# A change to a kernel

A Trainium2 kernel in Tile for eight cores. Each change is traced through the code before it is run; then its result is given, and at the end why.

## The inputs

From the reference program:

~~~python
D_MODEL = 2048
BATCH = 1
SEQ = 256
DEPTH = 2
HEAD_DIM = 128
N_RET_HEADS = D_MODEL // (2 * HEAD_DIM)
N_NA_HEADS = D_MODEL // (2 * HEAD_DIM)
N_DIFF_HEADS = D_MODEL // (2 * HEAD_DIM)
N_X_HEADS = 4
X_HEAD_DIM = 128
N_MEM = 256
GRID_W = 64
NA_WIN_ROWS = 8
NA_WIN_COLS = 16
RET_CHUNK = 128
ATTN_BLOCK = 128
FFN_HIDDEN = -((-8 * D_MODEL) // (3 * 256)) * 256
RMS_EPS = 1e-6
kernel_name = "hybrid_retention_na_diffattn_encoder"
~~~

The reference program's inputs, by name, type and shape, before any split over the cores:

~~~text
x: bfloat16 [1, 256, 2048]
mem: bfloat16 [1, 256, 2048]
norm_mix_g: bfloat16 [2, 2048]
norm_xattn_g: bfloat16 [2, 2048]
norm_mem_g: bfloat16 [2, 2048]
norm_ffn_g: bfloat16 [2, 2048]
w_in_ab: bfloat16 [1, 2048, 7168]
ret_decay_fwd: bfloat16 [1, 8]
ret_decay_bwd: bfloat16 [1, 8]
ret_out_g: bfloat16 [1, 128]
na_q_g: bfloat16 [1, 128]
na_k_g: bfloat16 [1, 128]
na_rpb: bfloat16 [1, 8, 15, 31]
w_out_ab: bfloat16 [1, 2048, 2048]
w_in_c: bfloat16 [1, 2048, 6144]
diff_q_g: bfloat16 [1, 128]
diff_k_g: bfloat16 [1, 128]
lambda_q1: bfloat16 [1, 128]
lambda_k1: bfloat16 [1, 128]
lambda_q2: bfloat16 [1, 128]
lambda_k2: bfloat16 [1, 128]
diff_out_g: bfloat16 [1, 256]
w_out_c: bfloat16 [1, 2048, 2048]
w_xq: bfloat16 [2, 2048, 512]
w_xkv: bfloat16 [2, 2048, 1024]
w_xo: bfloat16 [2, 512, 2048]
xq_g: bfloat16 [2, 128]
xk_g: bfloat16 [2, 128]
w_ffn_in: bfloat16 [2, 2048, 11264]
w_ffn_out: bfloat16 [2, 5632, 2048]
~~~

## The kernel

This version passes the check below. Parts that the changes do not touch are left out, as marked.

~~~python
import math
import numpy as np
import concourse.bass as bass
from concourse import mybir
BF = mybir.dt.bfloat16
F16 = mybir.dt.float16
F32 = mybir.dt.float32
AF = mybir.ActivationFunctionType
OP = mybir.AluOpType
AX = mybir.AxisListType
GROUPS = [list(range(8))]
ALL = ("core_a", "core_b", "hbm")
EPS = 1e-6
D = 2048
SC = 128 ** -0.5
LAM_INIT = 0.8 - 0.6 * math.exp(-0.3)
def input_shard_spec():
    return {
        "na_rpb": (None, ALL, None, None),
        "ret_decay_fwd": (None, ALL),
        "ret_decay_bwd": (None, ALL),
        "w_out_ab": (None, None, ALL),
        "w_out_c": (None, None, ALL),
        "w_xq": (None, None, ("core_a", "core_b")),
        "w_xkv": (None, None, ALL),
        "w_xo": (None, None, ALL),
        "w_ffn_out": (None, None, ALL),
    }
def kernel(tc, ins, outs):
# ... lines 30 to 32 left out
    with es:
        wp = es.enter_context(tc.sbuf_pool(name="wp", bufs=1))
        cp = es.enter_context(tc.sbuf_pool(name="cp", bufs=1))
        ap_ = es.enter_context(tc.sbuf_pool(name="ap", bufs=1))
        tp = es.enter_context(tc.sbuf_pool(name="tp", bufs=2))
        t1p = es.enter_context(tc.sbuf_pool(name="t1p", bufs=9))
        pa = es.enter_context(tc.psum_pool(name="pa", bufs=3))
        pt = es.enter_context(tc.psum_pool(name="pt", bufs=5))
        _body(tc, nc, ins, outs, wp, cp, ap_, tp, t1p, pa, pt)
LAT = 170.0
class Model:
    def __init__(self):
        self.free = {"pe": 0.0, "act": 0.0, "dve": 0.0, "pool": 0.0}
        self.ready = {}
        self.used = {}
        self.floor = {}
        self.fin = 0.0
    def at(self, ap, eng):
        t, e = self.ready.get(ap.tensor.name, (0.0, eng))
        return t if e == eng else t + LAT
    def run(self, eng, name, args, kw):
        aps = [a for a in list(args) + list(kw.values()) if hasattr(a, "tensor") and hasattr(a, "shape")]
# ... lines 55 to 57 left out
        acc = kw.get("accum_out")
        reads = [a for a in aps if a is not out and a is not acc]
        size = lambda a: math.prod(a.shape[1:])
        n = max(size(a) for a in ([out] + reads[:1] if name.startswith("reduce") else [out]))
        if eng == "pe":
            four = name == "matmul" and reads[0].dtype == F32
            cost = max(n, 64) * 0.512 * (4 if four else 2 if reads[0].dtype == F32 else 1)
        elif eng == "act":
            cost = 100 + 0.85 * n + (100 if acc is not None else 0)
        elif eng == "dve":
            cost = 66 + 1.05 * n
        else:
            cost = 100 + 2.0 * n
        t = max([self.free[eng], self.floor.get(out.tensor.name, 0.0) + LAT] + [self.at(a, eng) for a in reads])
# ... lines 72 to 81 left out
    def exchange(self, pairs):
        t = self.free["pool"] + 700
        res = []
        for dst, src, _ in pairs:
            t = max(t, self.at(src, "pool") + 100)
            t += 2.85 * math.prod(src.shape[1:]) * (4 if src.dtype == F32 else 2)
            self.ready[dst.tensor.name] = (t + 350, "dma")
            res.append(t + 350 + LAT)
        self.free["pool"] = t + 1170
        self.fin = max(self.fin, res[-1])
        return res
class Engine:
    def __init__(self, real, key, model):
        self._real, self._key, self._model = real, key, model
    def __getattr__(self, name):
        f = getattr(self._real, name)
        if "dma" in name or not (
            name in ("matmul", "transpose", "activation", "iota", "reciprocal", "memset")
            or name.startswith(("tensor_", "scalar_tensor", "reduce_"))
        ):
            return f
        def call(*args, **kw):
            r = f(*args, **kw)
            self._model.run(self._key, name, args, kw)
            return r
        return call
class Slots:
    def __init__(self, pool, n, model):
        self.pool, self.n, self.model, self.names = pool, n, model, []
    def tile(self, shape, dt, **kw):
        t = self.pool.tile(shape, dt, **kw)
        name = t[:].tensor.name
        if len(self.names) >= self.n:
            self.model.floor[name] = self.model.used.get(self.names[-self.n], 0.0)
        self.names.append(name)
        return t
def _body(tc, nc, ins, outs, wp, cp, ap_, tp, t1p, pa, pt):
    M = Model()
    V, S, P = Engine(nc.vector, "dve", M), Engine(nc.scalar, "act", M), Engine(nc.gpsimd, "pool", M)
    SY, PE = nc.sync, Engine(nc.tensor, "pe", M)
    pa, pt, t1p = Slots(pa, 3, M), Slots(pt, 5, M), Slots(t1p, 9, M)
# ... lines 123 to 128 left out
    def wload(out, in_, depth=3):
        d = SY.dma_start(out=out, in_=in_)
        if len(loads) >= depth:
            tc.add_manual_dep(
# ... lines 133 to 137 left out
        if gate:
            tc.add_manual_dep(
# ... lines 140 to 145 left out
    def acc(n=256):
        return pa.tile([128, n], F32, name="acc")
    def psm(shape, dt=F32):
        return pt.tile(shape, dt, name="psm")
    def tmp(shape, dt, name):
        if shape[-1] == 1 or shape == [128, 2]:
            return tp.tile(shape, dt, name=name)
        return t1p.tile(shape, dt, name=name, tag="t1")
    yb = wp.tile([128, 22528], BF, name="yb", tag="w_fi")
    hbs = [ap_.tile([128, 6144], BF, name=f"hb{t}", tag=f"hall{t}") for t in range(2)]
# ... lines 156 to 170 left out
    cst = cp.tile([128, 320], F32, name="cst")
    SY.dma_start(out=cst[:], in_=cst_d[:, :])
    xt = [yb[:, t * 2048:(t + 1) * 2048] for t in range(2)]
    graw = cp.tile([32, 256], BF, name="graw")
# ... lines 175 to 186 left out
    identb = cp.tile([128, 128], BF, name="identb")
    V.tensor_copy(identb[:], ident)
    identh = cp.tile([128, 128], F16, name="identh")
    V.tensor_copy(identh[:], ident)
    maskb = cp.tile([128, 64], BF, name="maskb")
    V.tensor_copy(maskb[:], cst[:, 256:320])
    j2b = cp.tile([128, 128], BF, name="j2b")
    V.tensor_copy(j2b[:], cst[:, 128:256])
    ones = cp.tile([128, 128], F32, name="ones")
    V.memset(ones[:], 1.0)
    ones128 = cp.tile([128, 128], F32, name="ones128")
    V.memset(ones128[:], 1.0 / 128)
    eps = cp.tile([128, 1], F32, name="eps")
    V.memset(eps[:], EPS)
    hg = cp.tile([16, 128], BF, name="hg")
# ... lines 202 to 206 left out
    traw = cp.tile([128, 2, 4, 64], BF, name="traw")
# ... lines 208 to 212 left out
    dec = cp.tile([128, 2], BF, name="dec")
    P.dma_start(out=dec[:, 0:1], in_=bass.AP(ins["ret_decay_fwd"], 0, [[0, 128], [1, 1]]))
    P.dma_start(out=dec[:, 1:2], in_=bass.AP(ins["ret_decay_bwd"], 0, [[0, 128], [1, 1]]))
    slope = cp.tile([128, 1], F32, name="slope")
# ... lines 217 to 224 left out
    w_ab = wp.tile([128, 8, 2, 7, 128], BF, name="w_ab", tag="w_in")
    w_ab_v = ins["w_in_ab"][0].rearrange("(r p i) (t h c) -> t p r i h c", p=128, i=2, t=7, h=8)
    def load_ab(t):
        for i in range(2):
            wload(w_ab[:, :, i, t, :], w_ab_v[t][:, :, i, bass.ds(pid_s, 1), :].rearrange("p r h c -> p r (h c)"))
    load_ab(5)
    load_ab(4)
    class Ev:
        def __init__(self, t=None):
            self.t = t
            self.val = None
        def set(self, val=None, t=None):
            self.t = M.fin if t is None else t
            self.val = val
    def now():
        return M.free["pe"]
    def W(wait):
        return M.fin if wait else 0.0
    def drive(chains):
        live = [[p, k, g, 0.0, None, 0.0] for k, (p, g) in enumerate(chains)]
        while live:
# ... lines 246 to 264 left out
            try:
# ... lines 266 to 269 left out
                if isinstance(r, Ev):
                    best[4] = r
                else:
                    best[3] = r
            except StopIteration:
                live.remove(best)
            best[5] = M.fin
    def after(op, prev):
        tc.add_manual_dep(
            op.ins,
            prev.ins.name,
            mybir.DependencyInfo(mybir.DependencyClass.NoSync, mybir.DependencyReason.DATA),
            reason="order",
        )
    def rstd_rows(ms, tag):
        ln = tmp([128, 2], F32, "rs_ln")
        S.activation(ln[:], ms, AF.Ln, bias=eps[:], scale=1.0 / D)
        rc = ap_.tile([128, 2], F32, name="rc_" + tag)
# ... lines 288 to 294 left out
        rb = ap_.tile([128, 256], F32, name="rb_" + tag, tag="rb2", bufs=2)
# ... lines 296 to 300 left out
    def softmax_a(src, dt, name, n=128, scale=None, sm=None):
        nm = tmp([128, 1], F32, "sm_nm")
        V.reduce_max(nm[0:n, :], src, axis=AX.X, negate=True)
        if scale is not None:
            V.tensor_tensor(nm[0:n, :], nm[0:n, :], scale, OP.mult)
        p = tmp([128, 256], dt, name)
        if sm is None:
            sm = tmp([128, 1], F32, "sm_s")[:]
        kw = {} if scale is None else {"scale": scale}
        S.activation(p[0:n, :], src, AF.Exp, bias=nm[0:n, :], accum_out=sm[0:n, :], **kw)
        return p, sm
    def softmax_b(sm, n=128):
        ri = tmp([128, 1], F32, "sm_r")
        V.reciprocal(ri[0:n, :], sm[0:n, :])
        return ri
    def softmax(src, dt, name, n=128, scale=None):
        p, sm = softmax_a(src, dt, name, n, scale)
        return p, softmax_b(sm, n)
    def diag(ri, dt, n=128):
        dg = tmp([128, 128], dt, "sm_dg")
        V.tensor_scalar(dg[0:n, 0:n], cst[0:n, 0:n], ri[0:n], None, OP.mult)
        return dg
    def exchange(pairs):
        times = M.exchange(pairs)
        with tc.collective(replica_groups=GROUPS, shared_outs=[d for d, _, _ in pairs], sems=len(pairs)) as cc:
            incs = []
            for (dst, src, pat), sem in zip(pairs, cc.sems):
                incs.append(cc.remote_dma_broadcast_einops(dst, src, remote_sem=sem, repeat=pat))
            for (dst, src, pat), sem, inc in zip(pairs, cc.sems, incs):
                cc.wait_inc(sem, inc, acquire=[dst])
        return times
    def split_send(dst_hi, dst_lo, src):
        S.activation(dst_hi, src, AF.Copy)
        V.tensor_tensor(dst_lo, src, dst_hi, OP.subtract)
    AI = [(r, i) for r in range(8) for i in range(2)]
    TS = [slice(0, 128), slice(128, 256)]
    G_RET, G_NQ, G_NK, G_DQ, G_DK = 0, 1, 2, 3, 4
# ... lines 338 to 340 left out
    mt = [
        wp.tile([128, 2048], BF, name="mt0", tag="w_fo", bufs=3),
        ap_.tile([128, 2048], BF, name="mt1", tag="kvm"),
# ... lines 344 to 346 left out
    w_kv = [wp.tile([128, 8, 2, 128], BF, name=f"w_kv{l}", tag="w_fo", bufs=3) for l in range(2)]
    for l in range(2):
        wload(w_kv[l][:], ins["w_xkv"][l].rearrange("(r p i) c -> p r i c", p=128, i=2))
    xo_raw = ap_.tile([128, 2, 256], BF, name="xo_raw", tag="xs", bufs=2)
    SY.dma_start(out=xo_raw[:], in_=ins["x"][0][:, bass.ds(pid_s * 256, 256)].rearrange("(t p) c -> p t c", p=128))
    w_oab = wp.tile([128, 16, 256], BF, name="w_oab")
    for a in range(0, 16, 8):
        wload(w_oab[:, a:a + 8, :], ins["w_out_ab"][0][a * 128:(a + 8) * 128].rearrange("(a p) c -> p a c", p=128))
    def load_x(l):
        w_xq = wp.tile([128, 8, 2, 128], BF, name=f"w_xq{l}", tag="w_xq")
        w_xo = wp.tile([128, 4, 256], BF, name=f"w_xo{l}", tag="w_xo")
        wload(w_xq[:], ins["w_xq"][l].rearrange("(r p i) c -> p r i c", p=128, i=2))
        wload(w_xo[:], ins["w_xo"][l].rearrange("(h p) c -> p h c", p=128))
        return w_xq, w_xo
    w_x = load_x(0)
    def load_ffn_in(l):
        w = wp.tile([128, 8, 2, 1408], BF, name=f"w_fi{l}", tag="w_fi")
        v = ins["w_ffn_in"][l].rearrange("(r p i) (t h c) -> t p r i h c", p=128, i=2, t=2, h=8)
        for r in range(8):
            gsrc = v[0][:, r, :, bass.ds(pid_s, 1), :].rearrange("p i h c -> p i (h c)")
            usrc = v[1][:, r, :, bass.ds(pid_s, 1), :].rearrange("p i h c -> p i (h c)")
            wload(w[:, r, :, 0:704], gsrc, 2 + l)
            wload(w[:, r, :, 768:1408], usrc[:, :, 0:640], 2 + l)
            wload(w[:, r, :, 704:768], usrc[:, :, 640:704], 2 + l)
        return w
    def load_ffn_out(l):
        ws = []
        for r in range(8):
            if r < 3:
                w = wp.tile([128, 6, 256], BF, name=f"w_fo{l}", tag="w_fo", bufs=3)
            elif r == 7:
                w = ap_.tile([128, 6, 256], BF, name=f"w_fo{l}_{r}", tag="kvm")
            else:
                if r % 2 == 1:
                    w2 = ap_.tile([128, 2, 6, 256], BF, name=f"w_fo{l}_{r}", tag=("oan", "oar")[r // 2 - 1])
                w = w2[:, 1 - r % 2]
            wload(w[:, 0:5, :], ins["w_ffn_out"][l][r * 704:r * 704 + 640].rearrange("(c p) n -> p c n", p=128))
            wload(w[0:64, 5, :], ins["w_ffn_out"][l][r * 704 + 640:r * 704 + 704])
            ws.append(w)
        return ws
    w_fi = load_ffn_in(0)
    xhl = [ap_.tile([128, 4096], BF, name=f"xhl{t}", tag=f"xa{t}") for t in range(2)]
    xh, xl = [z[:].rearrange("p (r i f) -> p r i f", r=8, i=2) for z in xhl]
    hgT = cp.tile([128, 16], F32, name="hgT")
    sgT = cp.tile([128, 16], F32, name="sgT")
    kfT = cp.tile([128, 2], F32, name="kfT")
    ogT = cp.tile([128, 2], F32, name="ogT")
    gT = cp.tile([128, 2, 32], F32, name="gT")
    sel = cp.tile([128, 64], F32, name="sel")
    dmat = cp.tile([128, 2, 256], F32, name="dmat")
    ali = cp.tile([128, 2, 256], BF, name="ali")
    nlam = cp.tile([128, 1], F32, name="nlam")
    am = ap_.tile([128, 2, 256], F32, name="am")
    xres0 = ap_.tile([128, 2, 256], F32, name="xres0", tag="xres", bufs=2)
    oan = ap_.tile([128, 2, 8, 2, 128], F16, name="oan", tag="oan")
    oar = ap_.tile([128, 2, 8, 2, 128], F16, name="oar", tag="oar")
    E = {}
    def ev(k):
        return E.setdefault(k, Ev())
    def x_chain():
        ms = ap_.tile([128, 2], F32, name="ms_x0")
        junk = yb[:, 20480:22528]
        def gains(n):
            for i in range(2):
                g_ps = psm([128, 32], BF)
                PE.transpose(g_ps[:, 0:n], graw[0:n, i::2], identb[0:n, 0:n])
                V.tensor_copy(gT[:, i, 0:n], g_ps[:, 0:n])
# ... lines 414 to 439 left out
    PROJ = [(5, "nk", 8600), (4, "nq", 11600), (6, "nv", 14600), (1, "rk", 17600), (0, "rq", 20500), (3, "rg", 23500), (2, "rv", 26500)]
    def proj_chain():
        for t, name, arrive in PROJ:
            yield Ev(arrive)
            ps = acc()
            if name in ("nv", "rv"):
                for kb in range(2):
                    for k, (r, i) in enumerate(AI):
# ... lines 448 to 452 left out
                        if k % 4 == 3:
                            yield W(0)
            else:
                for k, (r, i) in enumerate(AI):
                    if name == "nk":
# ... lines 458 to 463 left out
    def evac(name, scale=None):
# ... lines 465 to 468 left out
        if name in ("nv", "rv"):
            v = ap_.tile([128, 2, 128], F32, name=name)
            for kb in range(2):
                S.activation(v[:, kb, :], ps[:, kb * 128:(kb + 1) * 128], AF.Copy, scale=rc[:, kb:kb + 1])
            return v
        q = (tmp if name in ("nk", "nq", "rg") else lambda a, b, c: ap_.tile(a, b, name=c))([128, 256], F32, name)
        if scale is None:
            V.tensor_tensor(q[:], ps[:], rb[:], OP.mult)
        else:
            V.scalar_tensor_tensor(q[:], ps[:], scale, rb[:], OP.mult, OP.mult)
        return q
    def headnorm(src, gcol, out):
        sq = tmp([128, 256], F32, "hn_sq")
        S.activation(sq[:], src, AF.Square)
        yield W(1)
        ss = psm([128, 256])
        PE.matmul(ss[:], ones128[:], sq[:], start=True, stop=True)
        r = tmp([128, 256], F32, "hn_r")
        S.activation(r[:], ss[:], AF.Ln, bias=eps[:])
        S.activation(r[:], r[:], AF.Exp, scale=-0.5)
        V.scalar_tensor_tensor(out, src, gcol, r[:], OP.mult, OP.mult)
    def na_norm(name, g):
        q = yield from evac(name)
        out = ap_.tile([128, 256], F32, name=name + "n")
        yield from headnorm(q[:], g, out[:])
        ev(name + "n").set(out)
    def val_chain(name):
        v = yield from evac(name)
        ev(name + "n").set(v)
    osn = ap_.tile([128, 2, 2, 128], F16, name="osn")
    def na_attn(h):
        for k in ("nkn", "nqn", "nvn"):
            yield ev(k)
        nkn, nqn, nv = [ev(k).val for k in ("nkn", "nqn", "nvn")]
        lp = psm([128, 4, 64])
        PE.matmul(lp[:], j2b[:], traw[:, h, :, :], start=True, stop=False)
        PE.matmul(lp[:], identb[:], maskb[:].unsqueeze(1).to_broadcast([128, 4, 64]), start=False, stop=False)
        PE.matmul(lp[:], nqn[:, h * 128:(h + 1) * 128], nkn[:], start=False, stop=True)
        p_, ri = softmax(lp[:].rearrange("p a b -> p (a b)"), F32, "na_p")
        dg = diag(ri, F32)
        yield W(1)
        tps = psm([128, 2, 128])
        for kb in range(2):
            PE.matmul(tps[:, kb, :], p_[:, kb * 128:(kb + 1) * 128], dg[:], start=True, stop=True)
        pts = tmp([128, 2, 128], F32, "na_pt")
        V.tensor_copy(pts[:], tps[:])
        yield W(1)
        on_ps = psm([128, 128])
        for kb in range(2):
            PE.matmul(on_ps[:], nv[:, kb, :], pts[:, kb, :], start=kb == 0, stop=kb == 1)
        split_send(osn[:, h, 0, :], osn[:, h, 1, :], on_ps[:])
        exchange([(oan[:, h], osn[:, h], "R p l f -> S p R l f")])
        ev(("na", h)).set()
    def dec_chain():
        yield Ev(19500)
        dmn = cp.tile([128, 2], F32, name="dmn")
        V.tensor_scalar(dmn[:], dec[:], 0.0, None, OP.min)
        dmx = cp.tile([128, 2], F32, name="dmx")
        V.tensor_scalar(dmx[:], dec[:], 0.0, None, OP.max)
        dab = cp.tile([128, 2], F32, name="dab")
        V.tensor_tensor(dab[:], dmn[:], dmx[:], OP.subtract)
        nslope = cp.tile([128, 1], F32, name="nslope")
        V.tensor_scalar(nslope[:], slope[:], -1.0, None, OP.mult)
        yield W(1)
        dex = cp.tile([128, 2], F32, name="dex")
        S.activation(dex[:], dab[:], AF.Exp)
        dln = cp.tile([128, 2], F32, name="dln")
        S.activation(dln[:], dex[:], AF.Ln, bias=ones[:, 0:1])
        yield W(1)
        lg = cp.tile([128, 2], F32, name="lg")
        V.tensor_tensor(lg[:], dmn[:], dln[:], OP.subtract)
        nlg = cp.tile([128, 2], F32, name="nlg")
        V.tensor_scalar(nlg[:], lg[:], -1.0, None, OP.mult)
        nio = yb[:, 4096:5120].bitcast(F32).rearrange("p (t d) -> p t d", t=2)
        P.iota(nio, [[-128, 2], [1, 256]], base=0, channel_multiplier=-1, allow_small_or_imprecise_dtypes=True)
        de = yb[:, 5120:6144].bitcast(F32).rearrange("p (t d) -> p t d", t=2)
        P.tensor_scalar(de, nio, 0.0, lg[:, 0:1], OP.max, OP.mult)
        de2 = yb[:, 6144:7168].bitcast(F32).rearrange("p (t d) -> p t d", t=2)
        P.tensor_scalar(de2, nio, 0.0, nlg[:, 1:2], OP.min, OP.mult)
        P.tensor_tensor(de, de, de2, OP.add)
        yield W(1)
        S.activation(dmat[:], de, AF.Exp)
        P.tensor_scalar(de2, nio, nslope[:], None, OP.mult)
        yield W(1)
        V.scalar_tensor_tensor(ali[:], nio, slope[:], de2, OP.mult, OP.min)
        lpr = cp.tile([128, 2], F32, name="lpr")
        V.tensor_tensor(lpr[:, 0:1], hgT[:, 11:12], hgT[:, 12:13], OP.mult)
        V.tensor_tensor(lpr[:, 1:2], hgT[:, 13:14], hgT[:, 14:15], OP.mult)
        ev("dmat").set()
        yield W(1)
        l_ps = psm([128, 2])
        PE.matmul(l_ps[:], ones[:], lpr[:], start=True, stop=True)
        lex = cp.tile([128, 2], F32, name="lex")
        S.activation(lex[:], l_ps[:], AF.Exp)
        V.tensor_tensor(nlam[:], lex[:, 1:2], lex[:, 0:1], OP.subtract)
        V.tensor_scalar(nlam[:], nlam[:], -LAM_INIT, None, OP.add)
        yield W(0)
    def ret_scores():
        rk = yield from evac("rk", SC)
        rq = yield from evac("rq")
        yield W(1)
        yield ev("dmat")
        for kb in range(2):
            sp = psm([128, 256])
            PE.matmul(sp[:], rk[:, kb * 128:(kb + 1) * 128], rq[:], start=True, stop=True)
            V.tensor_tensor(am[:, kb, :], sp[:], dmat[:, kb, :], OP.mult)
        ev("am").set()
    def ret_gate():
        rg = yield from evac("rg")
        ge = ap_.tile([128, 256], F32, name="ge")
        S.activation(ge[:], rg[:], AF.Exp, scale=-1.0)
        yield W(1)
        V.tensor_scalar(ge[:], ge[:], 1e30, None, OP.min)
        yield W(1)
        S.activation(ge[:], ge[:], AF.Ln, bias=ones[:, 0:1])
        S.activation(ge[:], ge[:], AF.Exp, scale=-1.0)
        yield W(1)
        V.scalar_tensor_tensor(ge[:], ge[:], hgT[:, G_RET:G_RET + 1], rg[:], OP.mult, OP.mult)
        ev("ge").set(ge)
    def ret_attn(h):
        for k in ("am", "ge", "rvn"):
            yield ev(k)
        if h == 0:
            E["osr"] = ap_.tile([128, 2, 2, 128], F16, name="osr", tag="rk")
        osr = E["osr"]
        ge, rv = ev("ge").val, ev("rvn").val
        hs = slice(h * 128, (h + 1) * 128)
        or_ps = psm([128, 128])
        for kb in range(2):
            PE.matmul(or_ps[:], rv[:, kb, :], am[:, kb, hs], start=kb == 0, stop=kb == 1)
        sq = tmp([128, 128], F32, "r_sq")
        S.activation(sq[:], or_ps[:], AF.Square)
        og = tmp([128, 128], F32, "r_og")
        V.tensor_tensor(og[:], or_ps[:], ge[:, hs], OP.mult)
        yield W(1)
        ss = psm([128, 128])
        PE.matmul(ss[:], ones128[:], sq[:], start=True, stop=True)
        r = tmp([128, 128], F32, "r_r")
        S.activation(r[:], ss[:], AF.Ln, bias=eps[:])
        S.activation(r[:], r[:], AF.Exp, scale=-0.5)
        V.tensor_tensor(og[:], og[:], r[:], OP.mult)
        split_send(osr[:, h, 0, :], osr[:, h, 1, :], og[:])
        exchange([(oar[:, h], osr[:, h], "R p l f -> S p R l f")])
        ev(("ret", h)).set()
    w0 = w_kv[0][:].rearrange("p r i c -> p (r i) c")
    w0l = hbs[1][:, 0:2048].rearrange("p (a c) -> p a c", c=128)
    w1f = w_kv[1][:].rearrange("p r i c -> p (r i) c").bitcast(F16)
    mT = hbs[0][:, 0:4096].rearrange("p (r i f) -> p r i f", r=8, i=2)
    def mem_weights():
        yield Ev(38000)
        for r in range(0, 8, 2):
            a = slice(2 * r, 2 * r + 4)
            def gb(l):
                g = gT[:, :, 8 + 8 * l + r:10 + 8 * l + r].rearrange("p i r -> p r i").unsqueeze(3)
                return g.to_broadcast([128, 2, 2, 128])
            o32 = 2048 + 1024 * (r // 2 % 2)
            w32 = hbs[1][:, o32:o32 + 1024].bitcast(F32).rearrange("p (a c) -> p a c", c=128)
            V.tensor_tensor(w32.rearrange("p (r i) c -> p r i c", i=2), w_kv[0][:, r:r + 2], gb(0), OP.mult)
            V.tensor_copy(w0[:, a], w32)
            V.tensor_tensor(w0l[:, a], w32, w0[:, a], OP.subtract)
            P.tensor_tensor(w1f[:, a].rearrange("p (r i) c -> p r i c", i=2), w_kv[1][:, r:r + 2], gb(1), OP.mult)
            yield W(1)
        ev("memw").set()
    def mem_x():
        yield Ev(33000)
        for k, (r, i) in enumerate(AI):
            ps = psm([128, 256], BF)
            for t in range(2):
                PE.transpose(ps[:, t * 128:(t + 1) * 128], mt[t][:, r * 256 + i:(r + 1) * 256:2], identb[:])
            S.activation(mT[:, r, i, :], ps[:], AF.Copy)
            yield W(1)
        ev("mT").set()
    def mem_sq():
        yield Ev(34000)
        ms = ap_.tile([128, 2], F32, name="ms_m")
        S.activation(hbs[1][:, 4096:6144], mt[0][:], AF.Square, accum_out=ms[:, 0:1])
        yield W(1)
        S.activation(hbs[1][:, 4096:6144], mt[1][:], AF.Square, accum_out=ms[:, 1:2])
        yield W(1)
        rc, rb = yield from rstd_rows(ms[:], "m")
        yield W(0)
        ev("rbm").set(rb)
    kva = {}
    def mem_kv(l):
        yield ev("mT")
        yield ev("memw")
        ws = ((w0, w0l), (w1f,))[l]
        if l == 1:
            yield ev(("xkv", 0))
        kv = tmp([128, 256], (F32, F16)[l], f"kvs{l}")
        ps = acc()
        for k in range(16):
            for j, w in enumerate(ws):
                PE.matmul(ps[:], w[:, k, :], mT[:, k // 2, k % 2, :], start=k + j == 0, stop=k == 15 and j == len(ws) - 1)
            if k % 4 == 3 and k < 15:
                yield W(0)
        yield ev("rbm")
        V.tensor_tensor(kv[:], ps[:], ev("rbm").val[:], OP.mult)
        if l == 0:
            yield ev("sent a00")
        kva[l] = ap_.tile([128, 8, 256], (F32, F16)[l], name=f"kva{l}", tag=f"hall{1 - l}")
        exchange([(kva[l][:], kv[:], "R p f -> S p R f")])
        ev(("kva", l)).set()
    xk, xv = {}, {}
    def kv_prep(l):
        yield ev(("kva", l))
        if l == 1:
            yield ev(("st", "b00"))
        dt = F32 if l == 0 else F16
        z = [tmp([128, 256], dt, f"kvm{l}{q_}") for q_ in range(2)]
        for q_ in range(2):
            V.tensor_copy(z[q_][:], kva[l][:, bass.ds(pid_v // 2 + 4 * q_, 1), :].rearrange("p o f -> p (o f)"))
        kn = ap_.tile([128, 256], dt, name=f"xkn{l}")
        yield from headnorm(z[0][:], kfT[:, l:l + 1], kn[:])
        xk[l] = kn
        vps = psm([128, 2, 128], dt)
        for kb in range(2):
            PE.transpose(vps[:, kb, :], z[1][:, kb * 128:(kb + 1) * 128], ident if l == 0 else identh[:])
        vv = ap_.tile([128, 2, 128], dt, name=f"xvv{l}")
        V.tensor_copy(vv[:], vps[:])
        xv[l] = vv
        ev(("xkv", l)).set()
    def xres_chain():
        yield Ev(40000)
        for i in range(2):
            ps = psm([128, 256], BF)
            for t in range(2):
                PE.transpose(ps[:, t * 128:(t + 1) * 128], xo_raw[:, t, i::2], identb[:])
            V.tensor_copy(xres0[:, i, :], ps[:])
        ev("xres0").set()
    def resid(t, xres):
        ps = pa.tile([128, 2, 128], F32, name="acc")
        PE.matmul(ps[:], ident, xres[:, :, TS[t]], start=True, stop=False)
        return ps
    def new_x(tag):
        return ap_.tile([128, 2, 256], F32, name="xres" + tag, tag="xres", bufs=2)
    def loads0(op):
        gate.append(op)
        st["w_fo"] = load_ffn_out(0)
        st["w_x"] = load_x(1)
        layer1_loads()
    def post(t, ps, xtag, gidx, split, tag, want, then=None):
        xn = XT(xtag)
        tag = f"{tag}{t}"
        nl = 2 if split else 1
        xs = ap_.tile([128, 2, nl, 128], F16, name="xs" + tag, tag="xs", bufs=2)
        g = [gT[:, i, gidx:gidx + 1] for i in range(2)]
        sq = tmp([128, 2, 128], F32, "post_sq")
        S.activation(sq[:], ps[:], AF.Square)
        V.tensor_scalar(xs[:, 1, 0, :], ps[:, 1, :], g[1], None, OP.mult)
        S.activation(xs[:, 0, 0, :], ps[:, 0, :], AF.Copy, scale=g[0])
        if split:
            for i in (1, 0):
                V.scalar_tensor_tensor(xs[:, i, 1, :], ps[:, i, :], g[i], xs[:, i, 0, :], OP.mult, OP.subtract)
        xa = ap_.tile([128, 8, 2, nl, 128], F16, name="xa" + tag, tag=f"xa{t}")
        yield (-1,)
        yield W(1)
        s_ps = psm([128, 1])
        for i in range(2):
            PE.matmul(s_ps[:], sq[:, i, :], ones[:, 0:1], start=i == 0, stop=i == 1)
        ss = ap_.tile([128, 1], F32, name="ss" + tag)
        V.tensor_copy(ss[:], s_ps[:])
        op = S.activation(xn[:, :, TS[t]], ps[:], AF.Copy)
        if then:
            then(op)
        sa = ap_.tile([128, 8, 1], F32, name="sa" + tag)
        arrive = exchange([
            (xa[:].rearrange("p r i l f -> p r (i l f)"), xs[:].rearrange("p i l f -> p (i l f)"), "R p f -> S p R f"),
            (sa[:], ss[:], "R p f -> S p R f"),
        ])
        ev(("xa", tag)).set(xa, arrive[0])
        ev("sent " + tag).set(None, 0.0)
        yield W(1)
        ms = ap_.tile([128, 1], F32, name="ms" + tag)
        V.reduce_sum(ms[:], sa[:].rearrange("p r o -> p (r o)"), axis=AX.X)
        if want == "b":
            dg = tmp([128, 128], F32, "rs_dg")
            V.tensor_scalar(dg[:], ident, ms[:], None, OP.mult)
            yield W(1)
            b_ps = psm([128, 128])
            PE.matmul(b_ps[:], ones[:], dg[:], start=True, stop=True)
            rb = ap_.tile([128, 128], F32, name="rb_" + tag, tag="rb1", bufs=2)
            S.activation(rb[:], b_ps[:], AF.Ln, bias=eps[:], scale=1.0 / D)
            S.activation(rb[:], rb[:], AF.Exp, scale=-0.5)
            ev(("st", tag)).set(rb)
            return
        v = ap_.tile([128, 1], F32, name="v" + tag)
        V.tensor_scalar(v[:], ms[:], EPS / D, EPS * EPS, OP.mult, OP.add)
        if want == "v":
            ev(("st", tag)).set(v)
            return
        ln = tmp([128, 1], F32, "rs_ln")
        S.activation(ln[:], ms[:], AF.Ln, bias=eps[:], scale=1.0 / D)
        rc = ap_.tile([128, 1], F32, name="rc" + tag)
        S.activation(rc[:], ln[:], AF.Exp, scale=-0.5)
        dgv = ap_.tile([128, 128], F32, name="dgv" + tag, tag="rb1", bufs=2)
        V.tensor_scalar(dgv[:], ident, v[:], None, OP.mult)
        ev(("st", tag)).set((rc, dgv))
    st = {"w_x": w_x, "w_fi": w_fi, "w_fo": None}
    cnt = {}
    def both(key):
        cnt[key] = cnt.get(key, 0) + 1
        return cnt[key] == 2
    def mix0_out(t, x1):
        yield ev("xres0")
        yield ev(("na", t))
        ps = resid(t, xres0)
        for base, oa in ((8, oan), (0, oar)):
            if base == 0:
                yield ev(("ret", t))
            for h in range(8):
                for z in range(2):
                    for i in range(2):
                        last = (base, h, z, i) == (0, 7, 1, 1)
                        PE.matmul(ps[:, i, :], w_oab[:, base + h, i::2], oa[:, t, h, z, :], start=False, stop=last)
                if h % 2 == 1 and (base, h) != (0, 7):
                    yield W(0)
        yield from post(t, ps, x1, 25, True, "a0", "v")
    def xattn(l, t, src, xres, xn, gidx, tag):
        split = l == 0
        dt = F32 if split else F16
        nl = 2 if split else 1
        yield ev(("xa", f"{src}{t}"))
        xa, w_x = ev(("xa", f"{src}{t}")).val, st["w_x"]
        qps = psm([128, 128])
        k = 0
        for (r, i) in AI:
            for h in range(nl):
                PE.matmul(qps[:], w_x[0][:, r, i, :], xa[:, r, i, h, :], start=k == 0, stop=k == 16 * nl - 1)
                k += 1
                if k % 8 == 0:
                    yield W(0)
        q = tmp([128, 64], dt, f"x_q{l}")
        V.tensor_copy(q[:], qps[:, bass.ds((pid_v % 2) * 64, 64)])
        sq = tmp([128, 64], F32, "x_sq")
        V.tensor_tensor(sq[:], q[:], q[:], OP.mult)
        yield W(1)
        yield ev(("xkv", l))
        yield ev(("st", f"{src}{t}"))
        v = ev(("st", f"{src}{t}")).val
        ssp = psm([64, 1])
        PE.matmul(ssp[:], sq[:], ones128[:, 0:1], start=True, stop=False)
        PE.matmul(ssp[:], sel[:], v[:], start=False, stop=True)
        lp = psm([64, 256])
        PE.matmul(lp[:], q[:], xk[l][:], start=True, stop=True)
        rq_ = tmp([128, 1], F32, "x_r")
        S.activation(rq_[0:64, :], ssp[:], AF.Ln)
        S.activation(rq_[0:64, :], rq_[0:64, :], AF.Exp, scale=-0.5)
        p_, sm = softmax_a(lp[:], dt, f"x_p{l}", 64, rq_[0:64, :])
        yield (-1,)
        yield W(1)
        dg = diag(softmax_b(sm, 64), dt, 64)
        yield W(1)
        tps = psm([128, 2, 64])
        for kb in range(2):
            PE.matmul(tps[:, kb, :], p_[0:64, kb * 128:(kb + 1) * 128], dg[0:64, 0:64], start=True, stop=True)
        ptt = tmp([128, 2, 64], dt, f"x_pt{l}")
        V.tensor_copy(ptt[:], tps[:])
        yield W(1)
        ops = psm([128, 64])
        for kb in range(2):
            PE.matmul(ops[:], xv[l][:, kb, :], ptt[:, kb, :], start=kb == 0, stop=kb == 1)
        os_ = ap_.tile([128, nl, 64], F16, name=f"xos{tag}{t}", tag="xos", bufs=2)
        if split:
            split_send(os_[:, 0, :], os_[:, 1, :], ops[:])
        else:
            S.activation(os_[:, 0, :], ops[:], AF.Copy)
        oa = ap_.tile([128, 8, nl, 64], F16, name=f"xoa{tag}{t}", tag=f"xoa{t}")
        exchange([(oa[:], os_[:], "R p l f -> S p R l f")])
        yield W(1)
        ps = resid(t, XT(xres))
        for i in range(2):
            for k, (h, z) in enumerate([(h, z) for h in range(4) for z in range(nl)]):
                PE.matmul(ps[:, i, :], w_x[1][:, h, i::2], oa[:, 2 * h:2 * h + 2, z, :], start=False, stop=i == 1 and k == 4 * nl - 1)
        last = t == 0 and l == 0
        yield from post(t, ps, xn, gidx, False, tag, "b", loads0 if last else None)
    CORD = (5, 0, 1, 2, 3, 4)
    def ffn_in(l, t, src):
        hid = ap_.tile([128, 2, 3, 128], F16, name=f"hid{l}{t}", tag=f"hid{t}")
        P.memset(hid[64:128, 0, 0, :], 0.0)
        key = f"{src}{t}"
        yield ev(("xa", key))
        xa, w_fi = ev(("xa", key)).val, st["w_fi"]
        ha = ap_.tile([128, 2, 8, 3, 128], F16, name=f"hall{l}{t}", tag=f"hall{t}")
        def lin(ps, c0, last):
            for k, (r, i) in enumerate(AI):
                PE.matmul(ps, w_fi[:, r, i, c0:c0 + 128], xa[:, r, i, 0, :], start=k == 0, stop=k == 15)
                if k % 8 == 7 and not (last and k == 15):
                    yield W(0)
        def mm(c):
            ps = pa.tile([128, 2, 128], F32, name="acc")
            if c == 5:
                yield from lin(ps[:, 0, :], 640, True)
            else:
                yield from lin(ps[:, 0, :], c * 128, False)
                yield from lin(ps[:, 1, :], 768 + c * 128, True)
            return ps
        ahead = []
        for pos, c in enumerate(CORD):
            if pos == 0:
                ahead.append((yield from mm(CORD[0])))
                if ev(("st", key)).t is None or ev(("st", key)).t > now():
                    yield W(0)
                    ahead.append((yield from mm(CORD[1])))
                yield ev(("st", key))
            ps = ahead.pop(0) if ahead else (yield from mm(c))
            gu = tmp([128, 2, 128], F32, "f_gu")
            rb = ev(("st", key)).val
            if c == 5:
                n = 64
                V.tensor_tensor(gu[0:64, 0, :], ps[0:64, 0, :], rb[0:64, :], OP.mult)
                S.activation(gu[0:64, 1, :], ps[64:128, 0, :], AF.Copy)
                V.tensor_tensor(gu[0:64, 1, :], gu[0:64, 1, :], rb[0:64, :], OP.mult)
            else:
                n = 128
                V.tensor_tensor(gu[:], ps[:], rb[:].unsqueeze(1).to_broadcast([128, 2, 128]), OP.mult)
            sg = tmp([128, 128], F32, "f_s")
            S.activation(sg[0:n, :], gu[0:n, 0, :], AF.Exp, scale=-1.0)
            V.tensor_tensor(gu[0:n, 1, :], gu[0:n, 1, :], gu[0:n, 0, :], OP.mult)
            V.tensor_scalar(sg[0:n, :], sg[0:n, :], 1e30, None, OP.min)
            S.activation(sg[0:n, :], sg[0:n, :], AF.Ln, bias=ones[0:n, 0:1])
            S.activation(sg[0:n, :], sg[0:n, :], AF.Exp, scale=-1.0)
            V.tensor_tensor(hid[0:n, pos // 3, pos % 3, :], sg[0:n, :], gu[0:n, 1, :], OP.mult)
            if pos % 3 == 2:
                gr = pos // 3
                exchange([(
                    ha[:, gr].rearrange("p r c f -> p r (c f)"),
                    hid[:, gr].rearrange("p c f -> p (c f)"),
                    "R p f -> S p R f",
                )])
                ev(("ha", l, t, gr)).set(ha)
                if gr == 1 and both(("fi", l)) and l == 0:
                    st["w_fi"] = load_ffn_in(1)
            yield W(0)
    HORD = [(r, k) for r in range(8) for k in range(3)]
    def layer1_loads():
        w_c = wp.tile([128, 8, 2, 768], BF, name="w_c", tag="w_in")
        wcv = ins["w_in_c"][0].rearrange("(r p i) (t h c) -> t p r i h c", p=128, i=2, t=3, h=8)
        for t in (1, 0, 2):
            for r in range(0, 8, 4):
                for i in range(2):
                    wload(
                        w_c[:, r:r + 4, i, t * 256:(t + 1) * 256],
                        wcv[t][:, r:r + 4, i, bass.ds(pid_s, 1), :].rearrange("p r h c -> p r (h c)"),
                    )
        w_oc = wp.tile([128, 16, 256], BF, name="w_oc", tag="w_oab")
        for a in range(0, 16, 4):
            wload(w_oc[:, a:a + 4, :], ins["w_out_c"][0][a * 128:(a + 4) * 128].rearrange("(a p) c -> p a c", p=128))
        st["w_c"], st["w_oc"] = w_c, w_oc
# ... lines 918 to 935 left out
    def zero_pad(l, start):
        yield ev(start)
        yield now() + 3000
        for w in st["w_fo"]:
            V.memset(w[64:128, 5, :], 0.0)
            yield now() + 600
    def mix1_proj(t, dst):
        if t == 0 and dst == "dk":
            st["dq"] = ap_.tile([128, 2, 256], F16, name="dq", tag="nkn")
            st["dk"] = ap_.tile([128, 2, 256], F16, name="dk", tag="nqn")
            st["dv"] = ap_.tile([128, 2, 256], F16, name="dv", tag="nv")
# ... lines 947 to 950 left out
        ps = pa.tile([128, 2, 128], F32, name="acc")
# ... lines 952 to 959 left out
    def mix1_dv(t):
        yield ev(("xa", f"c0{t}"))
        w_c = st["w_c"]
        xa = ev(("xa", f"c0{t}")).val
        ps = acc()
        for k, (r, i) in enumerate(AI):
            PE.matmul(ps[:], xa[:, r, i, 0, :], w_c[:, r, i, 512:768], start=k == 0, stop=k == 15)
            if k % 4 == 3 and k < 15:
                yield W(0)
        yield ev(("st", f"c0{t}"))
        S.activation(st["dv"][:, t, :], ps[:], AF.Copy, scale=ev(("st", f"c0{t}")).val[0][:])
        ev(("dv", t)).set()
# ... lines 972 to 984 left out
    def diff_attn(h):
        for k in (("dk", 0), ("dk", 1), ("dq", h)):
            yield ev(k)
        if h == 0:
            st["osd"] = ap_.tile([128, 2, 2, 128], F16, name="osd", tag="osn")
            st["oad"] = ap_.tile([128, 2, 8, 2, 128], F16, name="oad", tag="hall0")
# ... lines 991 to 993 left out
        for c in range(2):
            lp = psm([128, 256])
            PE.matmul(lp[:], identb[:], ali[:, h, :], start=True, stop=False)
            PE.matmul(lp[:], dq[:, c, TS[h]], dk[:, c, :], start=False, stop=True)
            ps_.append(softmax_a(lp[:], F16, f"d_p{c}", sm=sm[:, c:c + 1])[0])
        yield (-1,)
        yield W(1)
        ri = tmp([128, 2], F32, "d_ri")
        V.reciprocal(ri[:], sm[:])
        dgs.append(diag(ri[:, 0:1], F16))
        V.tensor_tensor(ri[:, 1:2], ri[:, 1:2], nlam[:], OP.mult)
        dgs.append(diag(ri[:, 1:2], F16))
        yield W(1)
        tps = psm([128, 2, 128])
        for kb in range(2):
            for c in range(2):
                PE.matmul(tps[:, kb, :], ps_[c][:, kb * 128:(kb + 1) * 128], dgs[c][:], start=c == 0, stop=c == 1)
        ptd = tmp([128, 2, 128], F16, "d_pt")
        V.tensor_copy(ptd[:], tps[:])
        yield W(1)
        for k in range(2):
            yield ev(("dv", k))
        po = pa.tile([128, 2, 128], F32, name="acc")
# ... lines 1017 to 1032 left out
    def mix1_out(t, xres, xn):
        yield ev(("da", t))
        ps, oad, w_oc = resid(t, XT(xres)), st["oad"], st["w_oc"]
        for h in range(8):
            for e in range(2):
                for i in range(2):
                    PE.matmul(ps[:, i, :], w_oc[:, 2 * h + e, i::2], oad[:, t, h, e, :], start=False, stop=h + e + i == 9)
            if h % 2 == 1 and h < 7:
                yield W(0)
        yield from post(t, ps, xn, 26, False, "a1", "v")
    def ffn_out1(t, xn):
        yield ev(("ha", 1, t, 0))
        if t == 0:
            st["xtm"] = ap_.tile([128, 2, 256], F32, name="xtm", tag="am")
# ... lines 1047 to 1054 left out
        ya = ap_.tile([128, 8, 256], BF, name=f"ya{t}", tag=f"xa{t}")
# ... lines 1056 to 1068 left out
        yo = ap_.tile([128, 256], BF, name=f"yo{t}", tag="xs", bufs=2)
# ... lines 1070 to 1073 left out
    def XT(tag):
        if tag not in xs_:
            xs_[tag] = new_x(tag)
        return xs_[tag]
    EM = mybir.EngineType
    with tc.manual_schedule(engines={EM.PE, EM.Activation, EM.DVE}):
        drive([
# ... lines 1081 to 1104 left out
            (19, kv_prep(1)),
            (20, zero_pad(0, ("st", "b00"))),
            (20, ffn_in(0, 0, "b0")),
            (21, ffn_in(0, 1, "b0")),
# ... lines 1109 to 1133 left out
~~~

## The check

Each version is built for the chip and then run in the instruction-level simulator with its race detector on. The run must end, and the outputs must be finite and agree with the reference within bounds. A version can fail by a data race, a semaphore race, a deadlock, NaN or inf, wrong values, a read of memory that it has not written, or a refusal by the build. The simulator fills memory that was never written with NaN and refuses most reads of bytes that still belong to an earlier tile. Tile gives a tile its slot at its first write; tiles of one tag take their slots in the order in which the code first writes them, while other ready work may be reordered; a deadlock over slots is found when the kernel is built.

## Change 1, to the kernel above

~~~diff
--- before.py
+++ after.py
@@ -666,14 +666,15 @@
         V.tensor_tensor(kv[:], ps[:], ev("rbm").val[:], OP.mult)
         if l == 0:
             yield ev("sent a00")
-        kva[l] = ap_.tile([128, 8, 256], (F32, F16)[l], name=f"kva{l}", tag=f"hall{1 - l}")
+            kva[l] = ap_.tile([128, 8, 256], F32, name="kva0", tag="hall1")
+        else:
+            yield ev("sent b01")
+            kva[l] = wp.tile([128, 8, 256], F16, name="kva1", tag="w_in")
         exchange([(kva[l][:], kv[:], "R p f -> S p R f")])
         ev(("kva", l)).set()
     xk, xv = {}, {}
     def kv_prep(l):
         yield ev(("kva", l))
-        if l == 1:
-            yield ev(("st", "b00"))
         dt = F32 if l == 0 else F16
         z = [tmp([128, 256], dt, f"kvm{l}{q_}") for q_ in range(2)]
         for q_ in range(2):
~~~

### Trace

1. The diff in order.
   - `mem_kv(0)`: `kva0` keeps shape [128, 8, 256], F32 and tag `hall1`; only its spelling changes.
   - `mem_kv(1)`: a new `yield ev("sent b01")`, then `kva1` moves from `ap_` tag `hall0` to `wp` tag `w_in`, F16.
   - `kv_prep(1)`: `yield ev(("st", "b00"))` is removed.

2. `mem_kv(0)`. Before, `(F32, F16)[0]` gave F32 and `f"hall{1 - 0}"` gave `hall1`. The new line gives the same, after the same `yield ev("sent a00")`. This is unchanged.

3. Size of the new tile. `kva1` takes 8 * 256 * 2 = 4096 bytes per partition. `w_ab` takes 8 * 2 * 7 * 128 * 2 = 28672 and `w_c` takes 8 * 2 * 768 * 2 = 24576. A tag's slot has the size of its largest tile, so `w_in` stays at 28672 and SBUF does not grow. `hall0` still serves `hb0` at 12288 bytes and `hall00` at 2 * 8 * 3 * 128 * 2 = 12288.

4. Does the awaited event exist? `post` runs `ev("sent " + tag).set(None, 0.0)` with `tag = f"{tag}{t}"`. `ffn_in(0, 1, "b0")` waits for `("xa", "b01")`, which only a `post` with tag `b0` and t = 1 sets. That call also sets `sent b01`, so `mem_kv(1)` can resume when traced.

5. Operands. The exchange destination becomes an SBUF tile in `wp` instead of `ap_`, with the same F16 shape. `kv_prep(1)` reads it as `kva[l][:, bass.ds(pid_v // 2 + 4 * q_, 1), :]`, with the same indices. The writer, under the name `kva[1]`, is the exchange just before `ev(("kva", l)).set()`. Names and bounds hold.

6. Who else uses `w_in`? Pool `wp` has `bufs=1`, and these tiles give no `bufs` of their own, so there is one slot. Its users are `w_ab` (written from `load_ab(5)` onwards), `w_c` (written in `layer1_loads`) and now `kva1`.
   Which of the last two is written first? `layer1_loads` is called from `loads0`, which `xattn` passes as `then` when `t == 0 and l == 0`. `post` calls `then(op)` before its exchange, thus before `sent b00`. `kva1` is written after `sent b01`. With token half 0 ahead of half 1, the order is `w_ab`, `w_c`, `kva1`. The selection lines in `drive` are left out, but the half-0 chain likely gets its `("na", 0)` input first.

7. What releases `w_c`? Its printed reader is `mix1_dv(t)`: `PE.matmul(ps[:], xa[:, r, i, 0, :], w_c[:, r, i, 512:768], ...)`, run after `yield ev(("xa", f"c0{t}"))`. `c0` is the output of the first FFN. So `kva1` gets its slot only after `mix1_dv(1)` at k = 15, when both halves of the FFN have been computed and exchanged.

8. Can the FFN get that far while `kva1` waits? After `exchange`, `mem_kv(1)` sets `("kva", 1)` at the modelled finish time. The model's `floor` covers only `pa`, `pt` and `t1p`, so it knows nothing of `w_in`. `kv_prep(1)` becomes traceable at that time, with priority number 19 beside 20 and 21 of `ffn_in`.
   Its instructions include `V.tensor_copy(z[q_][:], kva[l]...)` twice, the `headnorm` matmul `PE.matmul(ss[:], ones128[:], sq[:], ...)`, and two transposes. The code stands under `tc.manual_schedule(engines={EM.PE, EM.Activation, EM.DVE})`, so these keep traced order on VectorE and TensorE. The Trainium skill's PSUM page calls VectorE a strict FIFO and has matmuls start and complete in program order, so later work cannot pass them.

9. The cycle. First trip: the DVE copy of `kva1` waits for the exchange; the exchange waits for the slot; the slot waits for `mix1_dv` matmuls. Those need `c0`, whose `ffn_in` pieces run `V.tensor_tensor(gu[:], ...)` for six `CORD` trips per half. The trips after the copy stand behind it on VectorE, and the `mix1_dv` matmuls stand behind `kv_prep(1)` on TensorE. Each waits for the next, for ever.
   Could reordering on Pool break it? Pool may send other exchanges first, but the blocked copy is on the manually ordered VectorE.

10. Removed `yield ev(("st", "b00"))`. It only timed tracing; data dependence on `kva1` remains through Tile. Without it `kv_prep(1)` is traced no later than before relative to its exchange, which does not relieve step 9. `kv`, an F16 tile of tag `t1`, is also now held across the new wait, a secondary pressure on nine slots.

11. Weighing. Sizes, dtypes and names hold. The slot order of `w_in` puts `kva1` behind `w_c`, whose readers come after consumers of `kva1`. That holds on any schedule keeping the traced engine orders, and it should be found at build as a slot deadlock. The remaining doubt is the unprinted selection in `drive`, which would have to trace half 1 ahead of half 0 or defer `kv_prep(1)` past the second mixer.

Verdict before the run: it deadlocks (chance of passing: 6 in 100).

### Result

The version deadlocked.

~~~text
concourse.bass_interp.DeadlockException: Deadlock detected!
Tile hid10_257 (needed by I-258, InstMemset from kernel.py::104) is waiting for a slot of tag 'hid0' of pool 'ap' (bufs=1); all of that tag's slots are held by hid00_250.
Tile hid11_259 (needed by I-260, InstMemset from kernel.py::104) is waiting for a slot of tag 'hid1' of pool 'ap' (bufs=1); all of that tag's slots are held by hid01_252.
Tile w_fi1_2024 (needed by I-2025, InstDMACopy from kernel.py::130) is waiting for a slot of tag 'w_fi' of pool 'wp' (bufs=1); all of that tag's slots are held by w_fi0_206.
Tile kva1_1557 (needed by I-1558, InstRemoteDMABroadcastHostgenTriggerAnt from kernel.py::325) is waiting for a slot of tag 'w_in' of pool 'wp' (bufs=1); all of that tag's slots are held by w_c_1394.
Tile acc_1803 (needed by I-1804, InstMatmult from kernel.py::104) is waiting for a slot of tag 'acc' (without tag= or offset=, a tile's tag is its name) of pool 'pa' (bufs=3); all of that tag's slots are held by acc_1693, acc_1748, acc_1770.
If the tiles on a line above must be live at the same time, raise bufs= for their tag or give some of them another tag.
Core 0, ins I-1560, InstRemoteDMABroadcastHostgenTriggerAnt from kernel.py::328 deadlocked waiting for instruction I-1558, InstRemoteDMABroadcastHostgenTriggerAnt from kernel.py::325 to complete in instruction I-1560
Core 0, ins I-1561, InstRemoteWaitInc from kernel.py::330 deadlocked waiting for instruction I-1560, InstRemoteDMABroadcastHostgenTriggerAnt from kernel.py::328 to complete in instruction I-1561
Core 0, ins I-1561, InstRemoteWaitInc from kernel.py::330 deadlocked waiting for instruction I-1558, InstRemoteDMABroadcastHostgenTriggerAnt from kernel.py::325 to start in instruction I-1561
Core 0, ins I-1597, InstRemoteDMABroadcastHostgenTriggerAnt from kernel.py::325 deadlocked waiting for instruction I-1561, InstRemoteWaitInc from kernel.py::330 to start in instruction I-1597
[cut]
~~~

## Trying a fix

Steps 6 to 9 found it. `kva1_1557` (I-1558) waits for the `w_in` slot that `w_c_1394` holds; I-1561 waits behind it. A repair can write `kva1` before `w_c`; moving the `layer1_loads` call keeps the new slot and both changed waits.

~~~diff
--- before.py
+++ after.py
@@ -672,4 +672,6 @@
             kva[l] = wp.tile([128, 8, 256], F16, name="kva1", tag="w_in")
         exchange([(kva[l][:], kv[:], "R p f -> S p R f")])
+        if l == 1:
+            layer1_loads()
         ev(("kva", l)).set()
     xk, xv = {}, {}
@@ -708,5 +710,4 @@
         st["w_fo"] = load_ffn_out(0)
         st["w_x"] = load_x(1)
-        layer1_loads()
     def post(t, ps, xtag, gidx, split, tag, want, then=None):
         xn = XT(xtag)
~~~

The order of `w_in` becomes `w_ab`, `kva1`, `w_c` by construction. `w_ab` is done with the projections, and `kv_prep(1)` needs nothing of layer 1. The sizes stay. The load chain keeps `w_fo`, `w_x`, `w_c`, and 1557 stands well before `w_fi1_2024`, so `w_c` should exist before its readers are traced. The risks are the left-out selection and gate lines, and a race that the deadlock hid. Chance of passing: 82 in 100.

The patched version passed the check.

The pass confirms that `kva1` ahead of `w_c` on `w_in` removes the deadlock and that the named risks did not come true; the patched version was not run on a chip. For the check, the patch cures the fault. It gives up the early start of the layer 1 loads. `w_oc`, whose tag is `w_oab`, moves with them although it needs no such order, so its loads could likely stay in `loads0`; no run tested that.

## Why change 1 failed

The rule that decides the case is that a tile gets its slot at its first write, and tiles of one tag are first written in code order. It comes from the check's text. A later tile of a tag with one slot therefore waits for every use of the earlier one. Here `kva1` waits for the uses of `w_c`, and the message has a later exchange, I-1597, waiting behind the exchange that writes `kva1`. That the uses of `w_c` need work held up in this way closes the cycle; the printed message does not show that link, and it rests partly on left-out lines. Before the change `layer1_loads()` in `loads0` was harmless, because `kva1` used `hall0` and `w_c` followed only `w_ab` on `w_in`.

On a chip. The build stops while the instructions are being ordered, so no program exists and nothing reaches a chip.

The trace in hindsight. The verdict of a deadlock was right. Step 6 decided it, and the result settles its doubt about the order of `w_c` and `kva1`. The pass of the patched version, which changes only that order and the time of the layer 1 loads, bears it out.

Step 9's "Pool may send other exchanges first" does not hold for I-1597 of a later exchange, which the message lists as waiting for I-1561 to start. The printed part of the message lists this chain and no VectorE instruction, so it does not confirm the VectorE part of step 9. Step 9 also gives `V.tensor_tensor(gu[:], ...)` to all six `CORD` trips; the trip with c == 5 uses `gu[0:64, 0, :]` and `gu[0:64, 1, :]` instead, which does not change the argument.

Step 7's "`c0` is the output of the first FFN" and `mix1_dv(1)` as the last reader rest on left-out lines. The sizes recount to 4096, 28672, 24576 and 12288 bytes. The `t1` pressure of step 10 is not among the reported slot waits, and the patched version, which still holds `kv` across the new wait, passed.

To carry over. When a tile is moved to a tag with one slot, list that tag's tiles in order of first write and check that no use of the previous holder depends on the new tile's write, on its consumers, or on work ordered behind either.
